# A change to a kernel

A Trainium2 kernel in Tile for eight cores. Each change is traced through the code before it is run; then its result is given, and at the end why.

## The inputs

From the reference program:

~~~python
D_MODEL = 1024
BATCH = 1
SEQ = 256
DEPTH = 2
GRID_W = 64
NA_HEADS = 8
NA_HEAD_DIM = 64
NA_WIDTH = NA_HEADS * NA_HEAD_DIM
NA_KR_MAX = 8
NA_KW = 16
HY_WIDTH = 512
HY_SHORT = 3
HY_POS_BANDS = 16
HY_POS_DIM = 1 + 2 * HY_POS_BANDS
HY_FFN_HIDDEN = 64
HY_DECAY_TARGET = 1e-2
HY_FAST_PCT = 0.3
HY_SLOW_PCT = 1.5
HY_FILTER_SCALE = 0.03
N_BRANCHES = 2
IN_WIDTH = 3 * NA_WIDTH + 3 * HY_WIDTH + N_BRANCHES * D_MODEL
PEER_HEADS = 8
PEER_NKEYS = 128
PEER_N = PEER_NKEYS * PEER_NKEYS
PEER_DKEY = 256
PEER_TOPK = 16
PEER_CHUNK = 128
EPS = 1e-6
kernel_name = "hybrid_na_hyena_peer_encoder"
_drawn_inputs = setup_float32
def setup_float32(seed: int = 0) -> dict:
    key = jax.random.key(0)
    ks = iter(jax.random.split(key, 32))
    def nrm(shape, scale):
        return jax.random.normal(next(ks), shape, jnp.float32) * scale
    return {
        "x": nrm((BATCH, SEQ, D_MODEL), 1.0),
        "norm1_g": 1.0 + nrm((DEPTH, D_MODEL), 0.02),
        "w_in": nrm((DEPTH, D_MODEL, IN_WIDTH), D_MODEL ** -0.5),
        "gate_b": nrm((DEPTH, N_BRANCHES, D_MODEL), 0.02),
        "na_q_g": 1.0 + nrm((DEPTH, NA_HEAD_DIM), 0.02),
        "na_k_g": 1.0 + nrm((DEPTH, NA_HEAD_DIM), 0.02),
        "na_rpb": nrm((DEPTH, NA_HEADS, 2 * NA_KR_MAX - 1, 2 * NA_KW - 1), 0.02),
        "hy_conv_w": nrm((DEPTH, HY_SHORT, 3 * HY_WIDTH), HY_SHORT ** -0.5),
        "hy_conv_b": nrm((DEPTH, 3 * HY_WIDTH), 0.02),
        "hy_w1": nrm((DEPTH, HY_POS_DIM, HY_FFN_HIDDEN), HY_POS_DIM ** -0.5),
        "hy_b1": nrm((DEPTH, HY_FFN_HIDDEN), 0.02),
        "hy_freq": 1.0 + nrm((DEPTH, HY_FFN_HIDDEN), 0.02),
        "hy_w2": nrm((DEPTH, HY_FFN_HIDDEN, HY_FFN_HIDDEN), HY_FFN_HIDDEN ** -0.5),
        "hy_b2": nrm((DEPTH, HY_FFN_HIDDEN), 0.02),
        "hy_w3": nrm((DEPTH, HY_FFN_HIDDEN, 2 * HY_WIDTH), HY_FILTER_SCALE * HY_FFN_HIDDEN ** -0.5),
        "hy_bias": nrm((DEPTH, HY_WIDTH), 1.0),
        "w_up_na": nrm((DEPTH, NA_WIDTH, D_MODEL), NA_WIDTH ** -0.5),
        "w_up_hy": nrm((DEPTH, HY_WIDTH, D_MODEL), HY_WIDTH ** -0.5),
        "w_out": nrm((DEPTH, D_MODEL, D_MODEL), D_MODEL ** -0.5),
        "norm2_g": 1.0 + nrm((DEPTH, D_MODEL), 0.02),
        "peer_wq": nrm((DEPTH, D_MODEL, PEER_HEADS * PEER_DKEY), D_MODEL ** -0.5),
        "peer_subkeys": nrm((DEPTH, PEER_HEADS, 2, PEER_NKEYS, PEER_DKEY // 2), (PEER_DKEY // 2) ** -0.5),
        "peer_u": nrm((DEPTH, PEER_N, D_MODEL), D_MODEL ** -0.5),
        "peer_v": nrm((DEPTH, PEER_N, D_MODEL), D_MODEL ** -0.5),
    }
def setup_float32(seed=0):
    import zlib
    import numpy as np
    out = dict(_drawn_inputs(seed))
    spreads = {}
    factors = {'gate_b': 8.0,
     'na_q_g': 8.0,
     'na_k_g': 8.0,
     'na_rpb': 8.0,
     'hy_b1': 8.0,
     'hy_freq': 8.0,
     'hy_b2': 8.0,
     'norm2_g': 8.0,
     'peer_wq': 2.918,
     'peer_subkeys': 2.918,
     'peer_u': 3.248,
     'peer_v': 2.905}
    for name, (base, spread) in spreads.items():
        noise = np.random.default_rng([zlib.crc32(name.encode()), seed]).standard_normal(out[name].shape)
        drawn = base * np.exp(spread * noise) if base else spread * noise
        out[name] = __import__('jax').numpy.asarray(drawn.astype(out[name].dtype))
    for name, factor in factors.items():
        out[name] = (out[name] * factor).astype(out[name].dtype)
    return out
def setup_inputs():
    return {k: jnp.asarray(v).astype(jnp.bfloat16) for k, v in setup_float32(0).items()}
~~~

## The kernel

This version passes the check below. Parts that the changes do not touch are left out, as marked.

~~~python
import math
import numpy as np
import concourse.bass as bass
from concourse import mybir
F32 = mybir.dt.float32
F16 = mybir.dt.float16
BF16 = mybir.dt.bfloat16
U16 = mybir.dt.uint16
AF = mybir.ActivationFunctionType
ALU = mybir.AluOpType
AX = mybir.AxisListType
GROUPS = [list(range(8))]
MESH = ("core_a", "core_b", "hbm")
EPS = 1e-6
NEG = -30000.0
# ... lines 16 to 29 left out
def host_constants():
# ... lines 31 to 33 left out
    fwd = np.zeros((256, 4, 128))
# ... lines 35 to 52 left out
    c["mask"] = np.tile(np.where(ok, 0.0, NEG), (2, 4)).astype(np.float16)
# ... lines 54 to 64 left out
    z = np.concatenate([tt, np.cos(fr * w), -np.sin(fr * w)], axis=-1).astype(np.float32)
# ... lines 66 to 69 left out
def kernel(tc, ins, outs):
    nc = tc.nc
    out = outs[0]
    V, S, P, T = nc.vector, nc.scalar, nc.gpsimd, nc.tensor
# ... lines 74 to 80 left out
    def allgather(dst, src):
        exchange(dst, src, "R p f -> S p R f", "repeat")
    def alltoall(dst, src):
        exchange(dst, src, "R p S f -> S p R f", "rearrange")
# ... lines 85 to 89 left out
    ):
        def psum(shape, dt, name, tag="mm"):
            return pp.tile(shape, dt, name=name, tag=tag, bufs={"mm": 4, "ax": 3, "gt": 1}[tag])
        bulk = []
        def load(dst, src, after=None, depth=3):
            b_ = nc.sync.dma_start(out=dst, in_=src)
            info = mybir.DependencyInfo(mybir.DependencyClass.Sync, mybir.DependencyReason.DATA)
            if len(bulk) >= depth:
                tc.add_manual_dep(b_.ins, bulk[-depth].ins.name, info, reason="few loads in flight")
            if after is not None:
                tc.add_manual_dep(b_.ins, after.ins.name, info, reason="keep the exchange ahead of the load")
# ... lines 101 to 103 left out
        manual.__enter__()
        xin = cp.tile([32, 1024], BF16, name="xin", tag="xio")
        nc.sync.dma_start(out=xin[:], in_=ins["x"][0])
# ... lines 107 to 113 stand in the diff
        idb = cp.tile([128, 128], BF16, name="idb")
        ones = cp.tile([128, 128], F32, name="ones")
        V.memset(ones[:], 1.0)
# ... lines 117 to 120 left out
        V.tensor_copy(idb[:], id16[:])
        V.tensor_copy(id32[:], id16[:])
        GRP = (1, 3, 0, 2, 4, 5)
        def load_win(l, after=None, depth=3):
            W = wp.tile([128, 8, 6, 64], BF16, name=f"win{l}", tag="win")
            Wg = wp.tile([128, 8, 2, 128], BF16, name=f"wg{l}", tag="wg")
            src = ins["w_in"][l].rearrange("(k p) n -> p k n", p=128)
# ... lines 128 to 130 left out
        def load_wg(l, Wg, after=None):
            src = ins["w_in"][l].rearrange("(k p) n -> p k n", p=128)
            for g in range(2):
                for kh in (slice(0, 4), slice(4, 8)):
                    load(Wg[:, kh, g, :], src[:, kh, bass.ds(pid * 128 + 3072 + 1024 * g, 128)], after)
        def const_load(k, shape, dt, eng=None):
            t_ = cp.tile(shape, dt, name="s_" + k)
            (eng or nc.sync).dma_start(out=t_[:], in_=cst[k][tuple(slice(None) for _ in shape)])
            return t_
        win = {0: load_win(0, None, 6)}
# ... lines 141 to 143 left out
        for r, k in ((R_B1, "hy_b1"), (R_FR, "hy_freq"), (R_B2, "hy_b2")):
            nc.gpsimd.dma_start(out=stgf[r : r + 1, :], in_=ins[k].rearrange("l c -> (l c)").unsqueeze(0))
# ... lines 146 to 148 left out
        nc.gpsimd.dma_start(out=hw1b[:], in_=ins["hy_w1"].rearrange("l a b -> a l b"))
# ... lines 150 to 153 left out
        for l in range(2):
            nc.sync.dma_start(out=hw2b[64 * l : 64 * l + 64, l, :], in_=ins["hy_w2"][l])
        for r, k in ((R_QG, "na_q_g"), (R_KG, "na_k_g")):
            nc.sync.dma_start(out=stg[r : r + 2, 0:64], in_=ins[k][:, :])
        cws = ins["hy_conv_w"].rearrange("l j (g c) -> (l j) g c", c=512)
        cbs = ins["hy_conv_b"].rearrange("l (g c) -> l g c", c=512)
# ... lines 160 to 173 left out
        def load_brev(l, after=None):
            brev = sp.tile([128, 2, 256], BF16, name=f"brev{l}", tag="brev")
# ... lines 176 to 179 left out
        def new_wup(l):
            return wp.tile([128, 2, 8, 128], BF16, name=f"wup{l}", tag="wup")
        def load_wup(l, na, b, after=None):
            nm = ("w_up_na", "w_up_hy")[b]
            for half in range(2):
                load(na[64 * half : 64 * half + 64, b], ins[nm][l].rearrange("(h p) d -> p h d", p=64), after)
        def load_wo(l, after=None):
# ... lines 187 to 190 left out
        def load_wq(l, after=None):
# ... lines 192 to 195 left out
            load(sk[:], ins["peer_subkeys"][l, 0].rearrange("a k d -> k a d"), after)
            return wq, sk
        def norm_gather(xT, row, name, fill=lambda n: None):
            sq = sp.tile([128, 8, 32], F32, name=f"sq{name}", tag="sq")
            sr = sp.tile([128, 2, 32], F32, name=f"sr{name}", tag="sr", bufs=2)
            xg = sp.tile([128, 8, 32], F32, name=f"xg{name}", tag="xg")
            gb = lambda k: g32[:, row + k : row + k + 4].unsqueeze(2).to_broadcast([128, 4, 32])
            for h in range(2):
                kh = slice(4 * h, 4 * h + 4)
                V.tensor_mul(sq[:, kh], xT[:, kh], xT[:, kh])
                V.tensor_reduce(sr[:, h, :], sq[:, kh].rearrange("p k t -> p t k"), axis=AX.X, op=ALU.add)
            fill(0)
            pss = psum([32, 1], F32, f"pss{name}")
            for h in range(2):
                T.matmul(pss[:], sr[:, h, :], ones[:, 0:1], start=(h == 0), stop=(h == 1))
            for h in range(2):
                V.tensor_mul(xg[:, 4 * h : 4 * h + 4], xT[:, 4 * h : 4 * h + 4], gb(4 * h))
# ... lines 213 to 217 left out
            V.tensor_scalar(dg[:], id32[0:32, 0:32], rs[:], None, op0=ALU.mult)
            fill(1)
            prs = psum([128, 32], F32, f"prs{name}")
            T.matmul(prs[:], ones[0:32, :], dg[:], start=True, stop=True)
            rb = prs[:].unsqueeze(1).to_broadcast([128, 8, 32])
            v3 = lambda a: a[:].rearrange("p (k t) -> p k t", k=8)
            hi = sp.tile([128, 256], F16, name=f"hi{name}", tag="hi")
            V.tensor_mul(v3(hi), xg[:], rb)
            hf_ = sp.tile([128, 256], F32, name=f"hf{name}", tag="hnf")
            V.tensor_mul(v3(hf_), xg[:], rb)
            lo = sp.tile([128, 256], F16, name=f"lo{name}", tag="lo")
            V.tensor_sub(lo[:], hf_[:], hi[:])
            return gather2(hi, lo, name)
        def gather2(hi, lo, name):
            Hs = [sp.tile([128, 8, 256], F16, name=f"{tg}{name}", tag=tg) for tg in ("Hh", "Hl")]
            with tc.collective(replica_groups=GROUPS, shared_outs=[Hs[0][:], Hs[1][:]], sems=2) as cc:
                incs = [
                    cc.remote_dma_broadcast_einops(H_[:], src[:], remote_sem=sm, repeat="R p f -> S p R f")
                    for H_, src, sm in zip(Hs, (hi, lo), cc.sems)
                ]
                for H_, sm, inc in zip(Hs, cc.sems, incs):
                    cc.wait_inc(sm, inc, acquire=[H_[:]])
            return [H_[:].rearrange("p r (k t) -> p r k t", k=8) for H_ in Hs]
        dum = cp.tile([128, 4], F32, name="dum")
# ... lines 242 to 249 stand in the diff
        V.tensor_scalar(xdg[:], id32[0:32, 0:32], xss[:], None, op0=ALU.mult)
        psa = psum([128, 36], BF16, "psa")
        T.transpose(psa[:], stga[:], idb[0:36, 0:36])
        g32 = cp.tile([128, 32], F32, name="g32")
        V.tensor_scalar_mul(g32[:], psa[:, 0:32], 32.0)
# ... lines 255 to 258 left out
        def rsin(dst, arg, name):
            kk = sp.tile([128, 256], F32, name=f"kk{name}", tag="e1")
            V.tensor_scalar(kk[:], arg, 1.0 / (2 * math.pi), MAGIC, op0=ALU.mult, op1=ALU.add)
            V.tensor_scalar(kk[:], kk[:], -MAGIC, None, op0=ALU.add)
            rr_ = sp.tile([128, 256], F32, name=f"rr{name}", tag="e0")
            V.scalar_tensor_tensor(rr_[:], kk[:], -2 * math.pi, arg, op0=ALU.mult, op1=ALU.add)
            V.tensor_scalar(rr_[:], rr_[:], 3.1415925, -3.1415925, op0=ALU.min, op1=ALU.max)
            S.activation(dst, rr_[:], AF.Sin)
        def filter_hidden():
            p1 = psum([128, 256], F32, "hp1")
            T.matmul(p1[:], hw1[:].rearrange("p l c -> p (l c)"), zpos[:], start=True, stop=True)
            a1 = sp.tile([128, 256], F32, name="a1", tag="m0")
            V.tensor_scalar(a1[:], p1[:], vecf[:, R_B1 : R_B1 + 1], vecf[:, R_FR : R_FR + 1], op0=ALU.add, op1=ALU.mult)
            h1 = sp.tile([128, 256], F32, name="h1", tag="m1")
            rsin(h1[:], a1[:], "a")
            yield
            p2 = psum([128, 256], F32, "hp2")
            T.matmul(p2[:], hw2[:], h1[:], start=True, stop=True)
            a2 = sp.tile([128, 256], F32, name="a2", tag="m0")
            V.tensor_scalar(a2[:], p2[:], vecf[:, R_B2 : R_B2 + 1], vecf[:, R_FR : R_FR + 1], op0=ALU.add, op1=ALU.mult)
            h2 = sp.tile([128, 256], F32, name="h2", tag="h2")
            rsin(h2[:], a2[:], "b")
# ... lines 281 to 329 stand in the diff
        S.activation(vecf[:, 0:3], pstf[:, 0:3], AF.Copy)
        hw1 = cp.tile([33, 2, 64], F32, name="hw1")
        S.activation(hw1[:], hw1b[:], AF.Copy)
        hw2 = cp.tile([128, 128], F32, name="hw2")
        S.activation(hw2[:], hw2b[:].rearrange("p l c -> p (l c)"), AF.Copy)
# ... lines 335 to 341 stand in the diff
        cA = cp.tile([128, 4, 2, 64], F32, name="cA")
        cB = cp.tile([128, 4, 2, 64], F32, name="cB")
        iota16 = cp.tile([128, 16], F16, name="iota16")
        P.iota(iota16[:], [[1, 16]], base=0, channel_multiplier=0, allow_small_or_imprecise_dtypes=True)
        irep = cp.tile([128, 128, 16], F16, name="irep")
        W, Wg = win[0]
        nxt = {}
        fwd = cp.tile([128, 2, 512], F32, name="fwd")
        for i in range(2):
            load(fwd[:, i], cst["fwd"][:, i], lo_op)
        hbias = cp.tile([128, 2, 64], BF16, name="hbias")
        load(hbias[:], ins["hy_bias"][:, :].unsqueeze(0).to_broadcast([128, 2, 64]), lo_op)
        flip = cp.tile([128, 128], F16, name="flip")
        load(flip[:], cst["flip"][:, :], lo_op)
        mask = cp.tile([128, 256], F16, name="mask")
        load(mask[:], cst["mask"][:, :], lo_op)
        load_wg(0, Wg, lo_op)
        brev = load_brev(0, lo_op)
# ... lines 360 to 362 left out
        wup = new_wup(0)
        load_wup(0, wup, 1, lo_op)
        load_wup(0, wup, 0, lo_op)
# ... lines 366 to 368 left out
        def load_u(l, after=None, q0=0, q1=16):
            un = []
            for q in range(q0, q1):
                u_ = wp.tile([128, 1024], BF16, name=f"un{l}_{q}", tag=f"uv{q}")
                load(u_[:], ins["peer_u"][l, 128 * q : 128 * q + 128, :], after)
# ... lines 374 to 376 left out
        def load_v(l, after=None, vt=(), q0=0, q1=16):
            vt = list(vt)
            for q in range(q0, q1):
                v_ = wp.tile([128, 1024], BF16, name=f"v{l}_{q}", tag=f"uv{q}")
                load(v_[:], ins["peer_v"][l].rearrange("(i j) d -> j i d", j=128)[:, q, :], after)
                vt.append(v_)
            return vt
        on_act = [False]
        def transpose_u(l, un, uT):
            for i in range(16):
                ptr = psum([128, 8, 128], BF16, f"ptr{l}_{i}", "ax")
                for k in range(8):
                    T.transpose(ptr[:, k, :], un[i][:, 128 * k : 128 * k + 128], idb[:])
                with tc.high_priority(-400):
                    if i % 2 == 0 and not on_act[0]:
                        V.tensor_copy(uT[:, i], ptr[:])
                    else:
                        S.activation(uT[:, i], ptr[:], AF.Copy)
                yield
        def take(gen, n=1):
            for _ in range(n):
                next(gen, None)
# ... lines 399 to 404 stand in the diff
                for g in range(3):
                    nl = nhl if g == 2 else 2
                    if hl >= nl:
                        continue
                    for k in range(8):
                        mm = T.matmul(
                            pj[g][:], W[:, k, 2 * g : 2 * g + 2, :].rearrange("p g f -> p (g f)"), H[hl][:, :, k, :],
                            start=(hl == 0 and k == 0), stop=(hl == nl - 1 and k == 7),
                        )
                        first.setdefault(hl, mm)
                if hl == 0 and l == 0:
                    pst = psum([128, 32], BF16, "pst", "ax")
                    T.transpose(pst[:], stg[:], idb[0:32, 0:32])
                    vec = cp.tile([128, 32], F32, name="vec")
                    S.activation(vec[:], pst[:], AF.Copy)
                    qkg = cp.tile([64, 2], F32, name="qkg")
                    V.scalar_tensor_tensor(
                        qkg[:], vec[0:64, R_QG : R_QG + 2], 8.0, vec[0:64, R_KG : R_KG + 2], op0=ALU.mult, op1=ALU.mult
                    )
                    take(filt)
            if l == 0:
                pass
            else:
                un = load_u(1, first[1])
# ... lines 429 to 436 stand in the diff
                take(utr, plan[p][1])
            pgt = psum([128, 2, 256], F32, f"pgt{l}", "gt")
            def gates():
                for b in range(2):
                    for m in range(8 * nhl):
                        T.matmul(
                            pgt[:, b, :], Wg[:, m % 8, b, :], H[m // 8][:, :, m % 8, :], start=(m == 0), stop=(m == 8 * nhl - 1)
                        )
# ... lines 445 to 457 stand in the diff
                u_ = sp.tile([128, 256], F32, name=f"u{l}_{g}", tag=f"e{g}")
                cw = lambda j: vec[lo_:128, R_CW + 6 * g + 3 * l + j : R_CW + 6 * g + 3 * l + j + 1]
                S.activation(
                    u_[lo_:128], pin[lo_:128], AF.Identity, bias=vec[lo_:128, R_CB + 2 * g + l : R_CB + 2 * g + l + 1], scale=cw(1)
                )
                V.scalar_tensor_tensor(u_[lo_:128, 1:256], pin[lo_:128, 0:255], cw(0), u_[lo_:128, 1:256], op0=ALU.mult, op1=ALU.add)
                V.scalar_tensor_tensor(u_[lo_:128, 0:255], pin[lo_:128, 1:256], cw(2), u_[lo_:128, 0:255], op0=ALU.mult, op1=ALU.add)
                cv[g] = u_
            mix = sp.tile([128, 4, 512], F32, name=f"mix{l}", tag="G")
            m2 = lambda n: mix[:, n, :].rearrange("p (i f) -> p i f", i=2)
            sqk, sc, pexp = m2(0)[0:64], m2(2), m2(3)
            for g in range(2):
                S.activation(sqk[:, g, :], pj[1 - g][0:64, :], AF.Square)
            conv(0)
            pcs = psum([128, 2, 2], F32, f"pcs{l}", "ax")
            for i in range(2):
                for g in range(2):
                    T.matmul(pcs[:, i, g : g + 1], sqk[:, g, 128 * i : 128 * i + 128], ones[0:64, 0:1], start=True, stop=True)
            rsk = sp.tile([128, 2, 2], F32, name=f"rsk{l}", tag="rsk", bufs=2)
            V.tensor_scalar_add(rsk[:], pcs[:], 64.0 * EPS)
            P.tensor_tensor(rsk[:].rearrange("p i g -> p (i g)"), rsk[:].rearrange("p i g -> p (i g)"), mhalf[:, 0:4], op=ALU.pow)
            if l == 0:
                take(filt)
            fillers("a")
            pz = psum([128, 2, 128], F32, f"pz{l}")
            for i in range(2):
                T.transpose(pz[:, i, :], cv[0][:, 128 * i : 128 * i + 128], id32[:])
            x1t = sp.tile([128, 2, 64], F32, name=f"x1t{l}", tag="x1t")
            S.activation(x1t[:], pz[:, :, 0:64], AF.Copy)
            zn = sp.tile([128, 2, 64], F32, name=f"zn{l}", tag="zn")
            V.tensor_mul(zn[:], pz[:, :, 64:128], x1t[:])
            kT = sp.tile([64, 256], F32, name=f"kT{l}", tag="kT")
            V.tensor_scalar(kT[:], pj[0][0:64, :], qkg[:, l : l + 1], None, op0=ALU.mult)
            qT = sp.tile([64, 256], F32, name=f"qT{l}", tag="qT")
            S.activation(qT[:], pj[1][0:64, :], AF.Copy)
            dgk = sp.tile([128, 2, 128], F32, name=f"dgk{l}", tag="dgk")
            for i in range(2):
                V.tensor_scalar(dgk[:, i, :], id32[:], rsk[:, i, 1:2], None, op0=ALU.mult)
            fillers("b")
            prk = psum([64, 256], F32, f"prk{l}", "ax")
            for i in range(2):
                T.matmul(prk[:, 128 * i : 128 * i + 128], ones[:, 0:64], dgk[:, i, :], start=True, stop=True)
# ... lines 500 to 517 stand in the diff
            V.tensor_mul(y2[:], pf[:], cB[:, :, l, :])
            yy = mix[:, 1, :].rearrange("p (c a f) -> p c a f", c=4, a=2)
# ... lines 520 to 531 stand in the diff
            bo = sp.tile([128, 256], F32, name=f"bo{l}", tag="bo")
            V.tensor_mul(bo[:], py[:], x0d[:])
            bhl = sp.tile([128, 256], F16, name=f"bhl{l}", tag="bhl")
            S.activation(bhl[0:kp], bo[0:kp], AF.Copy)
            if l == 0:
# ... lines 537 to 566 stand in the diff
            ahl = sp.tile([128, 256], F16, name=f"ahl{l}", tag="ahl")
            S.activation(ahl[0:kp], pa[0:kp], AF.Copy)
            if l == 0:
                V.tensor_sub(ahl[64:128, :], pa[64:128, :], ahl[64:128, :])
            AA = sp.tile([128, 8, 256], F16, name=f"AA{l}", tag="Hc1")
            allgather(AA[0:kp], ahl[0:kp])
            pup = [psum([128, 256], F32, f"pup{l}_{b}") for b in range(2)]
            m0 = sp.tile([128, 256], F32, name=f"m0_{l}", tag="m0")
            m1 = sp.tile([128, 256], F32, name=f"m1_{l}", tag="m1")
            fillers("h")
            for b in range(2):
                S.activation(gt[:, b, :], pgt[:, b, :], AF.Tanh, bias=gbh[:, 2 * l + b : 2 * l + b + 1], scale=0.5)
            for h in range(8):
                T.matmul(pup[1][:], wup[0:kp, 1, h, :], BB[0:kp, h, :], start=(h == 0), stop=(h == 7))
            V.scalar_tensor_tensor(m1[:], gt[:, 1, :], 1.0, pup[1][:], op0=ALU.add, op1=ALU.mult)
            fillers("i")
            gate_u = None
            for h in range(8):
                mm = T.matmul(pup[0][:], wup[0:kp, 0, h, :], AA[0:kp, h, :], start=(h == 0), stop=(h == 7))
                gate_u = gate_u or mm
            if l == 0:
                wq, sk = load_wq(0, gate_u)
            V.scalar_tensor_tensor(m0[:], gt[:, 0, :], 1.0, pup[0][:], op0=ALU.add, op1=ALU.mult)
# ... lines 590 to 592 left out
            if l == 0:
                ms_ = sp.tile([128, 256], F32, name=f"ms_{l}", tag="bo")
                V.tensor_add(ms_[:], m0[:], m1[:])
                V.tensor_sub(mg[:, :, 1, :], r3(ms_), mg[:, :, 0, :])
# ... lines 597 to 602 stand in the diff
            for h in range(2):
                kh = slice(4 * h, 4 * h + 4)
                px = psum([128, 4, nhl, 32], F32, f"px{l}_{h}")
                for d in range(4):
                    c0 = 512 * h + 128 * d
                    for k in range(8):
                        mm = T.matmul(px[:, d].rearrange("p a t -> p (a t)"), wo[:, k, c0 : c0 + 128], MG[:, k, :], start=(k == 0), stop=(k == 7))
                        gate_u = gate_u or mm
                V.scalar_tensor_tensor(x1[:, kh], px[:, :, 0, :], 0.5, xT[:, kh], op0=ALU.mult, op1=ALU.add)
                if l == 0:
                    V.scalar_tensor_tensor(x1[:, kh], px[:, :, 1, :], 0.5, x1[:, kh], op0=ALU.mult, op1=ALU.add)
# ... lines 614 to 617 left out
            H2 = norm_gather(x1, R_N2 + 8 * l, f"n2_{l}", lambda n: fillers(f"n{n}"))
            on_act[0] = False
            take(utr, 16)
            pskt = psum([128, 2, 128], BF16, f"pskt{l}", "ax")
            for p_ in range(2):
                T.transpose(pskt[:, p_, :], sk[:, p_, :], idb[:])
# ... lines 624 to 627 left out
            def dense():
                for ii in range(8):
                    pA = psum([128, 2, 256], F32, f"pA{l}_{ii}", "ax")
# ... lines 631 to 633 left out
                    S.activation(
                        G[:, 2 * ii : 2 * ii + 2].rearrange("p i r t -> p (i r t)"), pA[:].rearrange("p i t -> p (i t)"), AF.Gelu_apprx_tanh
                    )
                    yield
            agen = dense()
            qp = sp.tile([128, 2, 2, 8, 16], F32, name=f"qp{l}", tag="qp", bufs=1)
            pq = [psum([128, 256], F32, f"pq{l}_{p_}") for p_ in range(2)]
            first = None
            for hl in range(2):
                for p_ in range(2):
                    for k in range(8):
                        mm = T.matmul(
                            pq[p_][:], wq[:, k, 128 * p_ : 128 * p_ + 128], H2[hl][:, :, k, :],
                            start=(hl == 0 and k == 0), stop=(hl == 1 and k == 7),
# ... lines 648 to 654 stand in the diff
                            S.activation(qp[:, p_], src, AF.Copy)
                        else:
                            V.tensor_copy(qp[:, p_], src)
            psn = []
            for i in range(2):
                ps_ = psum([128, 2, 128], F32, f"psn{l}_{i}", "gt" if i == 0 else "mm")
                for p_ in range(2):
                    T.matmul(ps_[:, p_, :], qp[:, p_, i].rearrange("p r t -> p (r t)"), skT[:, p_, :], start=True, stop=True)
                if i == 1:
                    sc1 = sp.tile([128, 2, 128], F32, name=f"sc1_{l}", tag="sqn")
                    S.activation(sc1[:], ps_[:], AF.Copy)
# ... lines 666 to 673 left out
            def topk(i, hold=None):
                n_ = f"{l}_{i}"
# ... lines 676 to 681 left out
                V.tensor_add(
                    cand[:], tv[:, 0, :].unsqueeze(2).to_broadcast([128, 16, 16]), tv[:, 1, :].unsqueeze(1).to_broadcast([128, 16, 16])
                )
                fv = sp.tile([128, 16], F32, name=f"fv{n_}", tag="fv", bufs=2)
                fi = sp.tile([128, 16], U16, name=f"fi{n_}", tag="fi", bufs=2)
                tmp2 = sp.tile([128, 256], F32, name=f"tmp2{n_}", tag="m0")
# ... lines 688 to 694 stand in the diff
                sh = V.tensor_scalar(ai[:, 0, :], fi[:], 4, None, op0=ALU.logical_shift_right)
                if i == 1:
                    tc.add_manual_dep(
                        sh.ins, last_oh[0].ins.name,
                        mybir.DependencyInfo(mybir.DependencyClass.NoSync, mybir.DependencyReason.DATA), reason="tile 0 first",
# ... lines 700 to 703 left out
                V.tensor_tensor(
                    eq[:].rearrange("p a k b -> p (a k) b"),
                    ai[:].rearrange("p a k -> p (a k)").unsqueeze(2).to_broadcast([128, 32, 16]),
                    iota16[:].unsqueeze(1).to_broadcast([128, 32, 16]), op=ALU.is_equal,
                )
                dn = sp.tile([128, 16], F32, name=f"dn{n_}", tag="dn", bufs=2)
                V.tensor_scalar(dn[:], th[:], -1.0, 1.0, op0=ALU.mult, op1=ALU.add)
                V.tensor_mul(eq[:], eq[:], ix[:].unsqueeze(2).to_broadcast([128, 2, 16, 16]))
                V.reciprocal(dn[:], dn[:])
                with nc.allow_low_precision(reason="sum of one nonzero integer below 128"):
                    V.tensor_reduce(pk[:, 0:2, :], eq[:], axis=AX.X, op=ALU.add)
                ev = sp.tile([128, 16], F32, name=f"ev{n_}", tag="ev", bufs=2)
                V.scalar_tensor_tensor(ev[:], th[:], 1.0, dn[:], op0=ALU.add, op1=ALU.mult)
                es = sp.tile([128, 1], F32, name=f"es{n_}", tag="es", bufs=2)
                V.tensor_reduce(es[:], ev[:], axis=AX.X, op=ALU.add)
                er = sp.tile([128, 1], F32, name=f"er{n_}", tag="er", bufs=2)
                V.reciprocal(er[:], es[:])
                V.tensor_scalar(pk[:, 2, :], ev[:], er[:], None, op0=ALU.mult)
                yield pk
            def send(i, pk):
                n_ = f"{l}_{i}"
                ppk = psum([16, 3, 128], F16, f"ppk{n_}")
                for c in range(3):
                    T.transpose(ppk[:, c, :], pk[:, c, :], id16[:])
# ... lines 728 to 731 left out
                return rk
            def onehots(i, rk):
                n_ = f"{l}_{i}"
# ... lines 735 to 750 stand in the diff
                ob = sp.tile([128, 128, 16], F16, name=f"ob{n_}", tag="Hc1")
                bc = lambda c: hk[:, c, :].unsqueeze(1).to_broadcast([128, 128, 16])
                V.tensor_tensor(ob[:], irep[:], bc(1), op=ALU.is_equal)
                V.tensor_tensor(oa[:], irep[:], bc(0), op=ALU.is_equal)
                last_oh[0] = V.tensor_tensor(oa[:], oa[:], bc(2), op=ALU.mult)
                return oa, ob
            def weights(i, oa, ob):
                n_ = f"{l}_{i}"
                ws = sp.tile([128, 128, 16], F16, name=f"ws{n_}", tag="ws")
                for q in range(4):
                    pw = psum([128, 4, 128], F32, f"pw{n_}_{q}")
                    for t_ in range(4):
                        T.matmul(pw[:, t_, :], ob[:, :, 4 * q + t_], oa[:, :, 4 * q + t_], start=True, stop=True)
                    if q % 2 == 0:
                        V.tensor_copy(ws[:, :, 4 * q : 4 * q + 4].rearrange("p i t -> p t i"), pw[:])
                    else:
                        S.activation(ws[:, :, 4 * q : 4 * q + 4].rearrange("p i t -> p t i"), pw[:], AF.Copy)
                WR = sp.tile([128, 8, 256], F16, name=f"WR{n_}", tag="Hl")
                alltoall(WR[:], ws[:].rearrange("p (s i) t -> p s (i t)", s=8))
                return WR
            xN = sp.tile([128, 8, 32], F32, name=f"x2_{l}", tag="xT")
            os_, OR = {}, {}
            def scale(i, WR):
# ... lines 774 to 778 left out
            def expert_out(i):
                n_ = f"{l}_{i}"
                tk = slice(16 * i, 16 * i + 16)
                os_ = sp.tile([128, 8, 8, 16], F16, name=f"os{n_}", tag="os", bufs=2)
                OR[i] = sp.tile([128, 8, 128], F16, name=f"OR{n_}", tag=("gt", "qp")[i])
                for dg_ in range(2):
                    po = psum([128, 4, 128], F32, f"po{n_}_{dg_}")
                    for d in range(4):
# ... lines 787 to 792 stand in the diff
                        yield
                    dst, src = os_[:, :, 4 * dg_ : 4 * dg_ + 4, :].rearrange("p r d t -> p d r t"), po[:].rearrange("p d (r t) -> p d r t", r=8)
                    if dg_ == 0:
                        V.tensor_copy(dst, src)
                    else:
                        S.activation(dst, src, AF.Copy)
                alltoall(OR[i][:], os_[:].rearrange("p r d t -> p r (d t)"))
                yield
            def combine(i):
                tk = slice(16 * i, 16 * i + 16)
                psm = psum([128, 128], F32, f"psm{l}_{i}", "ax")
                for r in range(8):
                    T.matmul(psm[:], id16[:], OR[i][:, r, :], start=(r == 0), stop=(r == 7))
                V.tensor_add(xN[:, :, tk], x1[:, :, tk], psm[:].rearrange("p (d t) -> p d t", d=8))
            last_oh = [None]
            top0, top1 = topk(0), topk(1)
            next(top0)
            pk0 = next(top0)
            next(top1)
            take(agen, 4)
            rk0 = send(0, pk0)
# ... lines 814 to 823 stand in the diff
            oh1 = onehots(1, rk1)
            take(out0, 3)
            WR1 = weights(1, *oh1)
            take(out0, 5)
            scale(1, WR1)
            out1 = expert_out(1)
            take(out1, 4)
            combine(0)
            take(out1, 5)
            combine(1)
            xT = xN
            if l == 0:
                (W, Wg), brev, wup, wo, (wq, sk) = nxt["win"], nxt["brev"], nxt["wup"], nxt["wo"], nxt["wq"]
                S.activation(dum[:, 3:4], xN[:, 0, 0:1], AF.Exp)
                H = norm_gather(xT, R_N1 + 8, "n1_1")
        xo = cp.tile([32, 1024], BF16, name="xo", tag="xio")
        for hh in range(2):
            pt = psum([32, 512], F32, f"pt{hh}")
            for k in range(4):
                T.transpose(pt[:, 128 * k : 128 * k + 128], xT[:, 4 * hh + k, :], id32[:])
# ... lines 844 to 848 left out
~~~

## The check

Each version is built for the chip and then run in the instruction-level simulator with its race detector on. The run must end, and the outputs must be finite and agree with the reference within bounds. A version can fail by a data race, a semaphore race, a deadlock, NaN or inf, wrong values, a read of memory that it has not written, or a refusal by the build. The simulator fills memory that was never written with NaN and refuses most reads of bytes that still belong to an earlier tile. Tile gives a tile its slot at its first write; tiles of one tag take their slots in the order in which the code first writes them, while other ready work may be reordered; a deadlock over slots is found when the kernel is built.

## Change 1, to the kernel above

~~~diff
--- before.py
+++ after.py
@@ -107,7 +107,7 @@
         id16 = cp.tile([128, 128], F16, name="id16")
         nc.scalar.dma_start(out=id16[:], in_=cst["id16"][:, :])
         stga = cp.tile([36, 128], BF16, name="stga")
-        nc.gpsimd.dma_start(out=stga[0:16, :], in_=ins["norm1_g"].rearrange("l (k p) -> (l k) p", p=128))
+        nc.sync.dma_start(out=stga[0:16, :], in_=ins["norm1_g"].rearrange("l (k p) -> (l k) p", p=128))
         nc.gpsimd.dma_start(out=stga[16:32, :], in_=ins["norm2_g"].rearrange("l (k p) -> (l k) p", p=128))
         nc.gpsimd.dma_start(out=stga[32:36, :], in_=ins["gate_b"].rearrange("l b p -> (l b) p"))
         id32 = cp.tile([128, 128], F32, name="id32")
@@ -242,8 +242,11 @@
         xjunk = sp.tile([32, 1024], BF16, name="xjunk", tag="gt")
         xss = cp.tile([32, 1], F32, name="xss")
         S.activation(xjunk[:], xin[:], AF.Square, accum_out=xss[:])
-        xf = sp.tile([32, 1024], F32, name="xf", tag="Hc0")
-        V.tensor_copy(xf[:], xin[:])
+        xT = sp.tile([128, 8, 32], F32, name="xT", tag="xT")
+        pxt = psum([128, 8, 32], BF16, "pxt")
+        for k in range(8):
+            T.transpose(pxt[:, k, :], xin[:, 128 * k : 128 * k + 128], idb[0:32, 0:32])
+        V.tensor_copy(xT[:], pxt[:])
         V.tensor_scalar_add(xss[:], xss[:], 1024.0 * EPS)
         P.tensor_tensor(xss[:], xss[:], mhalf[0:32, 0:1], op=ALU.pow)
         xdg = cp.tile([32, 32], F32, name="xdg")
@@ -281,49 +284,48 @@
             S.activation(dum[:, 1:2], h2[:, 0:1], AF.Exp)
             yield
             p3 = psum([128, 2, 256], F32, "hp3", "ax")
-            hf = sp.tile([128, 2, 4, 64], F32, name="hf", tag="gt")
+            hf = sp.tile([128, 2, 4, 64], F32, name="hf", tag="hfl")
             for i in range(2):
                 T.matmul(p3[:, i], h2[:, 128 * i : 128 * i + 128], hw3[:], start=True, stop=True)
                 V.tensor_mul(
                     hf[:, i], p3[:, i].rearrange("p (a c) -> p a c", c=64), decay[:, i].unsqueeze(1).to_broadcast([128, 4, 64])
                 )
             yield
-            gs = sp.tile([128, 4, 2, 2, 64], F32, name="gs", tag="ws")
-            for c in range(4):
-                pg = psum([128, 256], F32, f"pg{c}", "ax")
-                for i in range(2):
-                    T.matmul(
-                        pg[:], fwd[:, i, 128 * c : 128 * c + 128], hf[:, i].rearrange("p a c -> p (a c)"), start=(i == 0), stop=(i == 1)
-                    )
-                S.activation(gs[:, c].rearrange("p l s c -> p (l s c)"), pg[:], AF.Copy, scale=16.0)
-                if c == 1:
-                    yield
-            V.tensor_add(cA[:, 0:2], gs[:, 0:2, :, 0, :], gs[:, 0:2, :, 1, :])
-            V.tensor_add(cA[:, 0:2], cA[:, 0:2], hbias[:].unsqueeze(1).to_broadcast([128, 2, 2, 64]))
-            V.tensor_copy(cA[:, 2:4], cA[:, 0:2])
-            V.tensor_add(cA[0:1, 2], gs[0:1, 2, :, 0, :], gs[0:1, 2, :, 1, :])
-            V.tensor_add(cA[0:1, 2], cA[0:1, 2], hbias[0:1])
-            V.tensor_sub(cB[:, 0:2], gs[:, 2:4, :, 0, :], gs[:, 2:4, :, 1, :])
-            V.memset(cB[0:1, 0], 0.0)
-            V.tensor_copy(cB[:, 2:4], cB[:, 0:2])
-            yield
-        pxn = psum([128, 8, 32], F32, "pxn")
-        for k in range(8):
-            T.matmul(pxn[:, k, :], xf[:, 128 * k : 128 * k + 128], xdg[:], start=True, stop=True)
+            for l in range(2):
+                gs = sp.tile([128, 4, 2, 64], F32, name=f"gs{l}", tag="ws")
+                for c in range(4):
+                    pg = psum([128, 128], F32, f"pg{l}_{c}", "ax")
+                    for i in range(2):
+                        T.matmul(
+                            pg[:], fwd[:, i, 128 * c : 128 * c + 128], hf[:, i, 2 * l : 2 * l + 2].rearrange("p a c -> p (a c)"),
+                            start=(i == 0), stop=(i == 1),
+                        )
+                    S.activation(gs[:, c].rearrange("p s c -> p (s c)"), pg[:], AF.Copy, scale=16.0)
+                    if c == 1:
+                        yield
+                A, B = cA[:, :, l], cB[:, :, l]
+                V.tensor_add(A[:, 0:2], gs[:, 0:2, 0, :], gs[:, 0:2, 1, :])
+                V.tensor_add(A[:, 0:2], A[:, 0:2], hbias[:, l].unsqueeze(1).to_broadcast([128, 2, 64]))
+                V.tensor_copy(A[:, 2:4], A[:, 0:2])
+                V.tensor_add(A[0:1, 2], gs[0:1, 2, 0, :], gs[0:1, 2, 1, :])
+                V.tensor_add(A[0:1, 2], A[0:1, 2], hbias[0:1, l])
+                V.tensor_sub(B[:, 0:2], gs[:, 2:4, 0, :], gs[:, 2:4, 1, :])
+                V.memset(B[0:1, 0], 0.0)
+                V.tensor_copy(B[:, 2:4], B[:, 0:2])
+                yield
+        xg = sp.tile([128, 8, 32], F32, name="xg_x", tag="xg")
+        V.tensor_mul(xg[:], xT[:], g32[:, 0:8].unsqueeze(2).to_broadcast([128, 8, 32]))
+        pxr = psum([128, 32], F32, "pxr")
+        T.matmul(pxr[:], ones[0:32, :], xdg[:], start=True, stop=True)
         hi = sp.tile([128, 256], F16, name="hi_x", tag="hi")
         hf_ = sp.tile([128, 256], F32, name="hf_x", tag="hnf")
         lo = sp.tile([128, 256], F16, name="lo_x", tag="lo")
-        gx = g32[:, 0:8].unsqueeze(2).to_broadcast([128, 8, 32])
-        V.tensor_mul(hi[:].rearrange("p (k t) -> p k t", k=8), pxn[:], gx)
-        V.tensor_mul(hf_[:].rearrange("p (k t) -> p k t", k=8), pxn[:], gx)
+        rx = pxr[:].unsqueeze(1).to_broadcast([128, 8, 32])
+        V.tensor_mul(hi[:].rearrange("p (k t) -> p k t", k=8), xg[:], rx)
+        V.tensor_mul(hf_[:].rearrange("p (k t) -> p k t", k=8), xg[:], rx)
         lo_op = V.tensor_sub(lo[:], hf_[:], hi[:])
         H = gather2(hi, lo, "n1_0")
         S.activation(dum[0:32, 0:1], mhalf[0:32, 0:1], AF.Sin)
-        xT = sp.tile([128, 8, 32], F32, name="xT", tag="xT")
-        pxt = psum([128, 8, 32], BF16, "pxt")
-        for k in range(8):
-            T.transpose(pxt[:, k, :], xin[:, 128 * k : 128 * k + 128], idb[0:32, 0:32])
-        S.activation(xT[:], pxt[:], AF.Copy)
         pstf = psum([128, 4], BF16, "pstf", "ax")
         T.transpose(pstf[:, 0:3], stgf[:], idb[0:3, 0:3])
         vecf = cp.tile([128, 4], F32, name="vecf")
@@ -335,7 +337,6 @@
         hw3 = cp.tile([128, 256], F32, name="hw3")
         S.activation(hw3[:], hw3b[:].rearrange("p l s c -> p (l s c)"), AF.Copy)
         filt = filter_hidden()
-        next(filt)
         next(filt)
         iid = cp.tile([128, 2, 64], F32, name="iid")
         S.activation(iid[64:128], id32[64:128, 64:128].unsqueeze(1).to_broadcast([64, 2, 64]), AF.Copy)
@@ -399,6 +400,15 @@
         for l in range(2):
             nhl = 2 if l == 0 else 1
             kp = 64 * nhl
+            bm = sp.tile([128, 2, 256], F32, name=f"bm{l}", tag="bm")
+            def bias_mask():
+                pbm = psum([128, 2, 256], F32, f"pbm{l}", "ax")
+                for i in range(2):
+                    T.matmul(pbm[:, i, :], flip[:], brev[:, 1 - i, :], start=True, stop=False)
+                    T.matmul(pbm[:, i, :], id16[:], mask[:], start=False, stop=True)
+                S.activation(bm[:], pbm[:], AF.Copy)
+            if l == 1:
+                bias_mask()
             pj = [psum([128, 256], F32, f"pj{l}_{g}") for g in range(3)]
             first = {}
             for hl in range(2):
@@ -429,8 +439,8 @@
             uT = wp.tile([128, 16, 8, 128], BF16, name=f"uT{l}", tag="uT")
             utr = transpose_u(l, un, uT)
             plan = (
-                dict(a=(1, 0), b=(1, 0), c=(0, 0), d=(0, 0), e=(1, 0), f=(3, 0), g=(1, 1), h=(8, 1), i=(0, 2), j=(0, 3), n0=(0, 2), n1=(0, 1)),
-                dict(a=(1, 0), b=(1, 0), c=(0, 1), d=(0, 1), e=(2, 0), f=(0, 2), g=(0, 1), h=(0, 2), i=(0, 1), j=(0, 3), n0=(0, 2), n1=(0, 1)),
+                dict(a=(1, 0), b=(0, 0), c=(0, 0), e=(1, 0), f=(4, 0), g=(1, 1), h=(8, 1), i=(0, 2), j=(0, 3), n0=(0, 2), n1=(0, 1)),
+                dict(a=(1, 0), b=(1, 1), c=(0, 0), e=(1, 1), f=(1, 1), g=(0, 1), h=(0, 2), i=(0, 1), j=(0, 3), n0=(0, 2), n1=(0, 1)),
             )[l]
             def fillers(p):
                 take(gate_mm, plan[p][0])
@@ -445,13 +455,6 @@
                         if m % 4 == 3:
                             yield
             gate_mm = gates()
-            def bias_mask():
-                pbm = psum([128, 2, 256], F32, f"pbm{l}", "ax")
-                for i in range(2):
-                    T.matmul(pbm[:, i, :], flip[:], brev[:, 1 - i, :], start=True, stop=False)
-                    T.matmul(pbm[:, i, :], id16[:], mask[:], start=False, stop=True)
-                S.activation(bm[:], pbm[:], AF.Copy)
-            bm = sp.tile([128, 2, 256], F32, name=f"bm{l}", tag="bm")
             cv = {}
             def conv(g):
                 lo_, pin = (0, pj[2]) if g == 0 else (64, pj[0])
@@ -500,18 +503,19 @@
             V.tensor_mul(kT[:], kT[:], prk[:])
             fillers("c")
             if l == 0:
-                take(filt, 2)
+                take(filt)
+            vs = sp.tile([128, 256], F32, name=f"vs{l}", tag="vs")
+            S.activation(vs[64:128, :], pj[1][64:128, :], AF.Copy)
+            conv(1)
+            if l == 0:
+                bias_mask()
+            psc = psum([128, 2, 256], F32, f"psc{l}")
+            for i in range(2):
+                T.matmul(psc[:, i, :], qT[:, 128 * i : 128 * i + 128], kT[:], start=True, stop=True)
             pf = psum([128, 4, 64], F32, f"pf{l}")
             for c in range(4):
                 for i in range(2):
                     T.matmul(pf[:, c, :], fwd[:, i, 128 * c : 128 * c + 128], zn[:, i, :], start=(i == 0), stop=(i == 1))
-            vs = sp.tile([128, 256], F32, name=f"vs{l}", tag="vs")
-            S.activation(vs[64:128, :], pj[1][64:128, :], AF.Copy)
-            conv(1)
-            fillers("d")
-            psc = psum([128, 2, 256], F32, f"psc{l}")
-            for i in range(2):
-                T.matmul(psc[:, i, :], qT[:, 128 * i : 128 * i + 128], kT[:], start=True, stop=True)
             y1 = sp.tile([128, 4, 64], F32, name=f"y1_{l}", tag="y1")
             V.tensor_mul(y1[:], pf[:], cA[:, :, l, :])
             y2 = sp.tile([128, 4, 64], F32, name=f"y2_{l}", tag="y2")
@@ -520,12 +524,35 @@
             dup = lambda a: a.unsqueeze(2).to_broadcast([128, 2, 2, 64])
             V.tensor_sub(yy[:, 0:2], dup(y1[:, 0:2, :]), dup(y2[:, 2:4, :]))
             V.tensor_add(yy[:, 2:4], dup(y2[:, 0:2, :]), dup(y1[:, 2:4, :]))
-            bias_mask()
             fillers("e")
             pxd = psum([128, 256], F32, f"pxd{l}", "ax")
             T.matmul(pxd[:], iid[64:128].rearrange("p a f -> p (a f)"), cv[1][64:128, :], start=True, stop=True)
             x0d = sp.tile([128, 256], F32, name=f"x0d{l}", tag="x0d")
             S.activation(x0d[:], pxd[:], AF.Copy)
+            nmx = sp.tile([128, 2], F32, name=f"nmx{l}", tag="nmx")
+            ssum = sp.tile([128, 2], F32, name=f"ssum{l}", tag="ssum")
+            rsum = sp.tile([128, 2], F32, name=f"rsum{l}", tag="rsum")
+            for i in range(2):
+                V.scalar_tensor_tensor(sc[:, i, :], psc[:, i, :], rsk[:, i, 0:1], bm[:, i, :], op0=ALU.mult, op1=ALU.add)
+                V.tensor_reduce(nmx[:, i : i + 1], sc[:, i, :], axis=AX.X, op=ALU.max, negate=True)
+                S.activation(pexp[:, i, :], sc[:, i, :], AF.Exp, bias=nmx[:, i : i + 1], accum_out=ssum[:, i : i + 1])
+                V.reciprocal(rsum[:, i : i + 1], ssum[:, i : i + 1])
+                V.tensor_scalar(pexp[:, i, :], pexp[:, i, :], rsum[:, i : i + 1], None, op0=ALU.mult)
+            pvt = psum([128, 2, 64], F32, f"pvt{l}", "ax")
+            for i in range(2):
+                T.transpose(pvt[:, i, :], vs[64:128, 128 * i : 128 * i + 128], id32[64:128, 64:128])
+            vv = sp.tile([128, 2, 2, 64], F32, name=f"vv{l}", tag="vv")
+            S.activation(vv[:], pvt[:].unsqueeze(2).to_broadcast([128, 2, 2, 64]), AF.Copy)
+            fillers("f")
+            gt = sp.tile([128, 2, 256], F32, name=f"gt{l}", tag="gt")
+            ppt = psum([128, 2, 256], F32, f"ppt{l}")
+            for i in range(2):
+                for kt in range(2):
+                    T.transpose(ppt[:, kt, 128 * i : 128 * i + 128], pexp[:, i, 128 * kt : 128 * kt + 128], id32[:])
+            pT = sc
+            V.tensor_copy(pT[:, 0, :], ppt[:, 0, :])
+            S.activation(pT[:, 1, :], ppt[:, 1, :], AF.Copy)
+            fillers("g")
             py = psum([128, 256], F32, f"py{l}")
             for c in range(4):
                 T.matmul(py[:], yy[:, c].rearrange("p a f -> p (a f)"), inv[:, c, :], start=(c == 0), stop=(c == 3))
@@ -537,30 +564,6 @@
                 V.tensor_sub(bhl[64:128, :], bo[64:128, :], bhl[64:128, :])
             BB = sp.tile([128, 8, 256], F16, name=f"BB{l}", tag="Hc0")
             allgather(BB[0:kp], bhl[0:kp])
-            nmx = sp.tile([128, 2], F32, name=f"nmx{l}", tag="nmx")
-            ssum = sp.tile([128, 2], F32, name=f"ssum{l}", tag="ssum")
-            rsum = sp.tile([128, 2], F32, name=f"rsum{l}", tag="rsum")
-            for i in range(2):
-                V.scalar_tensor_tensor(sc[:, i, :], psc[:, i, :], rsk[:, i, 0:1], bm[:, i, :], op0=ALU.mult, op1=ALU.add)
-                V.tensor_reduce(nmx[:, i : i + 1], sc[:, i, :], axis=AX.X, op=ALU.max, negate=True)
-                S.activation(pexp[:, i, :], sc[:, i, :], AF.Exp, bias=nmx[:, i : i + 1], accum_out=ssum[:, i : i + 1])
-                V.reciprocal(rsum[:, i : i + 1], ssum[:, i : i + 1])
-                V.tensor_scalar(pexp[:, i, :], pexp[:, i, :], rsum[:, i : i + 1], None, op0=ALU.mult)
-            pvt = psum([128, 2, 64], F32, f"pvt{l}", "ax")
-            for i in range(2):
-                T.transpose(pvt[:, i, :], vs[64:128, 128 * i : 128 * i + 128], id32[64:128, 64:128])
-            vv = sp.tile([128, 2, 2, 64], F32, name=f"vv{l}", tag="vv")
-            S.activation(vv[:], pvt[:].unsqueeze(2).to_broadcast([128, 2, 2, 64]), AF.Copy)
-            fillers("f")
-            gt = sp.tile([128, 2, 256], F32, name=f"gt{l}", tag="gt")
-            ppt = psum([128, 2, 256], F32, f"ppt{l}")
-            for i in range(2):
-                for kt in range(2):
-                    T.transpose(ppt[:, kt, 128 * i : 128 * i + 128], pexp[:, i, 128 * kt : 128 * kt + 128], id32[:])
-            pT = sc
-            V.tensor_copy(pT[:, 0, :], ppt[:, 0, :])
-            S.activation(pT[:, 1, :], ppt[:, 1, :], AF.Copy)
-            fillers("g")
             pa = psum([128, 256], F32, f"pa{l}")
             for kt in range(2):
                 T.matmul(pa[:], vv[:, kt].rearrange("p a f -> p (a f)"), pT[:, kt, :], start=(kt == 0), stop=(kt == 1))
@@ -597,6 +600,8 @@
             MG = sp.tile([128, 8, 32 * nhl], F16, name=f"MG{l}", tag="MG")
             alltoall(MG[:], mg[:].rearrange("p r a t -> p r (a t)"))
             S.activation(dum[:, 2:3], m0[:, 0:1], AF.Gelu_apprx_tanh)
+            if l == 0:
+                take(filt, 2)
             fillers("j")
             x1 = sp.tile([128, 8, 32], F32, name=f"x1_{l}", tag="x1")
             gate_u = None
@@ -648,7 +653,7 @@
                         )
                         if first is None:
                             first = mm
-                            vt = load_v(l, first, (), 0, 12)
+                            vt = load_v(l, first)
                     if hl == 1:
                         src = pq[p_][:].rearrange("p (r i t) -> p i r t", r=8, i=2)
                         if p_ == 0:
@@ -688,7 +693,12 @@
                 top16(fv[:], fi[:], cand[:].rearrange("p a b -> p (a b)"), tmp2[:])
                 yield
                 nm = sp.tile([128, 1], F32, name=f"nm{n_}", tag="nm", bufs=2)
-                V.tensor_scalar(nm[:], fv[:, 0:1], -0.5, None, op0=ALU.mult)
+                sh = V.tensor_scalar(nm[:], fv[:, 0:1], -0.5, None, op0=ALU.mult)
+                if i == 1:
+                    tc.add_manual_dep(
+                        sh.ins, last_oh[0].ins.name,
+                        mybir.DependencyInfo(mybir.DependencyClass.NoSync, mybir.DependencyReason.DATA), reason="tile 0 first",
+                    )
                 th = sp.tile([128, 16], F32, name=f"th{n_}", tag="th", bufs=2)
                 S.activation(th[:], fv[:], AF.Tanh, bias=nm[:], scale=0.5)
                 ai = sp.tile([128, 2, 16], U16, name=f"ai{n_}", tag="ai", bufs=2)
@@ -735,16 +745,9 @@
                 phk = psum([128, 3, 16], F32, f"phk{n_}")
                 for h in range(8):
                     mm = T.matmul(phk[:].rearrange("p c t -> p (c t)"), sel[:, h, :], rk[:, h, :], start=(h == 0), stop=(h == 7))
-                if i == 0:
-                    vt.extend(load_v(l, mm, (), 12, 16))
                 if l == 0 and i == 0:
                     nxt["win"] = load_win(1, mm)
                     nxt["brev"] = load_brev(1, mm)
-                    nxt["wup"] = new_wup(1)
-                    load_wup(1, nxt["wup"], 1, mm)
-                elif l == 0:
-                    load_wg(1, nxt["win"][1], mm)
-                    load_wup(1, nxt["wup"], 0, mm)
                 hk = sp.tile([128, 3, 16], F16, name=f"hk{n_}", tag="hk", bufs=2)
                 V.tensor_copy(hk[:], phk[:])
                 oa = sp.tile([128, 128, 16], F16, name=f"oa{n_}", tag="Hc0")
@@ -787,6 +790,11 @@
                         c0 = 512 * dg_ + 128 * d
                         for e in range(16):
                             mm = T.matmul(po[:, d, :], vt[e][:, c0 : c0 + 128], Pm[:, e, :, tk], start=(e == 0), stop=(e == 15))
+                        if l == 0 and i == 0 and dg_ == 0 and d == 0:
+                            load_wg(1, nxt["win"][1], mm)
+                            nxt["wup"] = new_wup(1)
+                            load_wup(1, nxt["wup"], 1, mm)
+                            load_wup(1, nxt["wup"], 0, mm)
                         if l == 0 and i == 1 and dg_ == 0 and d == 0:
                             nxt["wo"] = load_wo(1, mm)
                             nxt["wq"] = load_wq(1, mm)
@@ -814,10 +822,10 @@
             take(agen, 1)
             oh0 = onehots(0, rk0)
             pk1 = next(top1)
+            take(agen, 2)
+            WR0 = weights(0, *oh0)
             take(agen, 1)
-            WR0 = weights(0, *oh0)
             rk1 = send(1, pk1)
-            take(agen, 2)
             scale(0, WR0)
             out0 = expert_out(0)
             take(out0, 1)
~~~

### Trace

1. Hunks, in the diff's order.
 - `stga[0:16]` now loads on the sync queue.
 - `xf` (tag Hc0) goes. `xT` and `pxt` move up, and the copy out becomes `V.tensor_copy`.
 - `hf` moves from tag `gt` to a new tag `hfl`. The filter transform is split per layer, with `gs0` and `gs1` in tag `ws` and `pg{l}_{c}` in `ax`. `pxn` is replaced by `xg_x` and `pxr`.
 - One of two `next(filt)` calls is removed.
 - `bm` and `bias_mask` move to the top of the layer loop. Layer 1 calls it before `pj`.
 - `plan` changes and loses "d".
 - `take(filt, 2)` after "c" becomes `take(filt)`. `vs`, `conv(1)`, `bias_mask` and `psc` move before `pf`.
 - The softmax block moves ahead of `py`.
 - `take(filt, 2)` is added after `MG` in layer 0.
 - `load_v` loads all 16 at once. A manual dep is added on `nm`. The layer 1 loads of `wg` and `wup` move into `expert_out`. The `agen` takes are reordered.

2. `stga`: the three loads write rows 0:16, 16:32 and 32:36, which are disjoint. The reader `T.transpose(psa[:], stga[:], ...)` is traced after all three, and Tile waits on each DMA's semaphore. Closed.

3. `xT`: is `idb` written before the moved transposes? `V.tensor_copy(idb[:], id16[:])` is earlier in the text. `pxt` is [128,8,32] BF16, 512 bytes, one bank, and its dtype matches the input, as a transpose needs. VectorE reads one PSUM source. Legal.

4. `pxr` and `xg`: `ones[0:32, :]` (32x128) with `xdg` (32x32) gives 128x32, the reciprocal norm broadcast over partitions. `xg` is x times g, from `xT` and `g32`, both written above. `hi = xg*rx` has one PSUM operand. The value is the old `pxn*gx`. Closed.

5. The generator is the part with a count in it. Its yields in the new text:
 - Y1 after `rsin(h1[:], a1[:], "a")`.
 - Y2 after `rsin(h2...)` and the Exp dummy.
 - Y3 after `hf`.
 - For l=0: Y4 at `if c == 1: yield`, then c=2,3 and the `A`/`B` writes, then Y5.
 - For l=1: Y6 at c == 1, then the `A`/`B` writes, then Y7.
 Layer 0's `cA[:, :, 0]` and `cB[:, :, 0]` are therefore written only on the fifth resume, and layer 1's on the seventh.

6. The resumes in layer 0, in text order:
 - `filt = filter_hidden()` and one `next(filt)`: reaches Y1.
 - `take(filt)` in the `hl == 0 and l == 0` block: Y2.
 - `take(filt)` before `fillers("a")`: Y3, `hf` written.
 - `take(filt)` after `fillers("c")`: Y4. Only `gs0[:, 0:2]` is filled.
 Then comes `V.tensor_mul(y1[:], pf[:], cA[:, :, l, :])` with l=0, and `V.tensor_mul(y2[:], pf[:], cB[:, :, l, :])`. At that point no line has written `cA` or `cB`.

7. Does another resume close the gap? `fillers` takes from `gate_mm` and `utr` only. Between the start of the layer loop and `y1` every line is printed, here or in the diff, and it holds just the three takes above. Before the loop, lines 360 to 362 and 366 to 368 are left out and could not be read. The old version checks the count: two nexts, one, one and two make six resumes against its five yields, so it was complete with no unseen resume. The new text with both nexts would meet Y5 exactly after "c" and Y7 exactly after `MG`; with one it is one short at both places.

8. What happens later? The `take(filt, 2)` after `MG` does resumes five and six. Resume five writes layer 0's coefficients after their read. Resume six stops at Y6, so `cA[:, :, 1]` and `cB[:, :, 1]` are never written, and layer 1's `y1` reads unwritten bytes as well. The layer 0 read is met first. `cA` and `cB` are `cp` tiles, `name="cA"`, with no earlier writer in any printed line. A dependency tracker orders a read after earlier writes in the trace; the later write can only be ordered after the read, so scheduling cannot rescue it.

9. `hf` lifetime: it is read after `gt` is written in layer 0, so leaving tag `gt` for `hfl` avoids a wait for that slot. `gs0` and `gs1` share `ws`; whatever the slot count, `gs0`'s last reads are traced before `gs1`'s first write. Growth is 2 KiB for `hf`.

10. PSUM tag `mm` (4 slots), layer 0: `pj0..2` and `pz` fill four. `psc` then needs a released slot, and the last reader of `pj0`, `conv(1)`, is now traced before `psc`. The last reader of `pj1`, `vs`, is also earlier than `pf`. `pj2` is read by `conv(0)`, earlier still. `pz` is read before `py`. `psc` is read by the softmax, now earlier than `pa`. No cycle.

11. `bias_mask` in layer 1 uses `ax` and `brev`, which `(W, Wg), brev, ... = nxt[...]` rebinds at the end of layer 0. `bm` is written before the softmax reads it in both layers.

12. Gates: `gates()` yields 8 times at nhl=2 and 4 at nhl=1. Layer 0 takes 1+1+4+1+8, and layer 1 takes 1+1+1+1=4, before the Tanh reads `pgt`. The only `fillers("d")` call went with its plan entry.

13. `load_v(l, first)`: tags uv12 to uv15 held `un`, whose last readers are issued earlier, by `take(utr, 16)` at the latest. `agen`: 4+1+2+1=8, all eight. The `nm` dep reads `last_oh[0]`, set in `onehots(0)` before `next(top1)` resumes. `nxt["wup"]` is set in `out0`, before `nxt` is unpacked. These close.

14. Weighing: one finding, certain on every schedule. Layer 0's `y1` multiplies by `cA` before any instruction has written it, because the filter generator is one resume short. NaN would follow in the sums if the read were let through, but the fault met first is the read itself. The forecast is a read of unwritten memory, with NaN as the runner-up.

Verdict before the run: it reads memory that it has not written, or goes out of bounds (chance of passing: 4 in 100).

### Result

The version read memory that it had not written, or went out of bounds.

~~~text
concourse.bass_interp.WorkerFailure: Worker process crashed during simulation: 1 (exit code 1), 2 (exit code 1), 3 (exit code 1), 4 (exit code 1), 5 (exit code 1), 6 (exit code 1), 7 (exit code 1), 8 (exit code 1)
Worker 1 raised RuntimeError: Attempt to read data for sbuf tensor cA_229 (id: 44) accessed memory that's uninitialized
(The other workers' errors are in this exception's `raised`, and on stderr.)
~~~

## Trying a fix

Steps 5 to 8 found this fault: worker 1's uninitialized `cA_229` (id 44) is the `cA` that layer 0's `y1` reads. The repair must supply one missing resume. Restoring the second `next(filt)` mends the layer 1 shortfall too and keeps `take(filt)` after "c".

~~~diff
--- before.py
+++ after.py
@@ -339,4 +339,5 @@
         filt = filter_hidden()
         next(filt)
+        next(filt)
         iid = cp.tile([128, 2, 64], F32, name="iid")
         S.activation(iid[64:128], id32[64:128, 64:128].unsqueeze(1).to_broadcast([64, 2, 64]), AF.Copy)
~~~

The resumes now total seven for seven yields: the fifth, after "c", writes layer 0's `cA` and `cB` before `y1`, and the seventh, after `MG`, writes layer 1's. The restored call needs only `hw2`, `vecf` and the scratch tiles it had in the passing version, so it adds no tile. A second fault hidden behind this crash, in the moved softmax or in the reordered loads, remains possible, but the printed slot orders and counts close. Chance of passing: 88 in 100.

The patched version passed the check.

The run confirms that the patched version passes the check; it was not run on a chip. The patch cures the fault. It gives up one line of the change, the removal of the second `next(filt)`, so the `h2` stage is again emitted before the projections. `take(filt, 2)` after "c" would also make the count five before `y1`. The forecast's "needs only" omits `dum`, whose column 1 that stage also writes.

## Why change 1 failed

A Python generator emits nothing until it is resumed, so what it writes exists for a reader only if enough resumes stand ahead of that reader in the text. This rests on the code, and the passing run bears it out. Six resumes against five yields protected the earlier kernel. A chip would be harmed: the program contains no write ahead of the read, so whatever bytes lay in SBUF would multiply the spectrum.

The trace in hindsight. Steps 5 to 8 decided it. The patched version has seven resumes for the seven yields, five of them before `y1`.

Step 10's "`pj0..2` and `pz` fill four" leaves a tile out of the failing version's order. With only one `next(filt)`, `hp2` (also tag `mm`) is first written by the take inside the projection loop, between the `pj` tiles and `pz`, so `pj0..2` and `hp2` are the first four and `pz` needs a slot that one of them has released: `hp2` is last read by `a2` and `pj2` by `conv(0)`, both ahead of `pz` in the text. In the patched version `hp2` is written before the `pj` tiles, and the step's count holds. Its finding of no cycle agrees with both builds, since the failing version reached the simulator.

Step 7 rested partly on left-out lines and said so, though its list omits lines 374 to 376, which also stand before the loop; the result settles that none of them resumes the generator in time. Step 8's second read, layer 1's `cA` and `cB`, was not reached by the failing run; the patched version writes them before that read.

To carry over. When a change adds yields to a generator or moves its `next` and `take` calls, number the yields and count the resumes emitted before each reader of what it writes, separately for each layer.
